# A change to a kernel

A Trainium2 kernel in raw Bass. Each change is traced through the code before it is run; then its result is given, and at the end why.

## The inputs

From the reference program:

~~~python
D_MODEL = 1024
BATCH = 1
SEQ = 256
DEPTH = 2
DEC_BATCH = 8
DEC_SEQ = 1
PAST_LEN = 1024
PAGE_SIZE = 128
HEAD_DIM = 64
DSWA_GROUPS = ((128, 1), (512, 4), (2048, 16))
HEADS_PER_GROUP = 2
A_HEADS = HEADS_PER_GROUP * len(DSWA_GROUPS)
A_WIDTH = A_HEADS * HEAD_DIM
A_OUT = HEADS_PER_GROUP * HEAD_DIM
CONV_WIDTH = 384
CONV_K = 3
C_HEADS = 4
C_DK = 64
C_DV = 64
C_WIDTH = C_HEADS * C_DK
CHUNK = 64
N_BRANCH = 3
D_FF = 4 * D_MODEL
ROPE_THETA = 10000.0
EPS = 1e-6
NEG_BIG = -1e30
LB_FLOOR = 1e-30
IN_COLS = 3 * A_WIDTH + 3 * CONV_WIDTH + 4 * C_WIDTH + N_BRANCH * D_MODEL
kernel_name = 'hybrid_dilated_conv_hgrn2_step'
_drawn_inputs = setup_inputs
def setup_inputs(seed: int = 0) -> dict:
    key = jax.random.key(seed)
    ks = jax.random.split(key, 24)
    d = D_MODEL
    def nrm(k, shape, scale=1.0):
        return jax.random.normal(k, shape, jnp.float32) * scale
    def kv_shape(win):
        return (DEPTH, DEC_BATCH, win, 2, HEADS_PER_GROUP, HEAD_DIM)
    return {
        'x_prompt': nrm(ks[0], (BATCH, SEQ, d)),
        'x_sample': nrm(ks[1], (DEC_BATCH, DEC_SEQ, d)),
        'cache_kv_w128': nrm(ks[2], kv_shape(DSWA_GROUPS[0][0])),
        'cache_kv_w512': nrm(ks[3], kv_shape(DSWA_GROUPS[1][0])),
        'cache_kv_w2048': nrm(ks[4], kv_shape(DSWA_GROUPS[2][0])),
        'state_conv': nrm(ks[5], (DEPTH, DEC_BATCH, CONV_K - 1, CONV_WIDTH)),
        'state_hgrn': nrm(ks[6], (DEPTH, DEC_BATCH, C_HEADS, C_DK, C_DV), 0.3),
        'w_in': nrm(ks[7], (DEPTH, d, IN_COLS), d ** -0.5),
        'b_gate': nrm(ks[8], (DEPTH, N_BRANCH * d), 0.1),
        'norm1': 1.0 + nrm(ks[9], (DEPTH, d), 0.05),
        'conv_w': nrm(ks[10], (DEPTH, CONV_K, CONV_WIDTH), CONV_K ** -0.5),
        'hgrn_lb': nrm(ks[11], (DEPTH, C_WIDTH), 0.5),
        'hgrn_norm': 1.0 + nrm(ks[12], (DEPTH, C_WIDTH), 0.05),
        'w_pa': nrm(ks[13], (DEPTH, A_OUT, d), A_OUT ** -0.5),
        'w_pb': nrm(ks[14], (DEPTH, CONV_WIDTH, d), CONV_WIDTH ** -0.5),
        'w_pc': nrm(ks[15], (DEPTH, C_WIDTH, d), C_WIDTH ** -0.5),
        'w_o': nrm(ks[16], (DEPTH, d, d), d ** -0.5),
        'norm2': 1.0 + nrm(ks[17], (DEPTH, d), 0.05),
        'w_up': nrm(ks[18], (DEPTH, d, D_FF), d ** -0.5),
        'w_down': nrm(ks[19], (DEPTH, D_FF, d), D_FF ** -0.5),
        'norm_f': 1.0 + nrm(ks[20], (d,), 0.05),
    }
def setup_inputs(seed=0):
    import zlib
    import numpy as np
    out = dict(_drawn_inputs(seed))
    spreads = {}
    factors = {'hgrn_norm': 2.861}
    for name, (base, spread) in spreads.items():
        noise = np.random.default_rng([zlib.crc32(name.encode()), seed]).standard_normal(out[name].shape)
        drawn = base * np.exp(spread * noise) if base else spread * noise
        out[name] = __import__('jax').numpy.asarray(drawn.astype(out[name].dtype))
    for name, factor in factors.items():
        out[name] = (out[name] * factor).astype(out[name].dtype)
    return out
~~~

## The kernel

This version passes the check below. Parts that the changes do not touch are left out, as marked.

~~~python
from contextlib import ExitStack
import numpy as np
import concourse.bass as bass
from concourse import mybir
F32 = mybir.dt.float32
F32R = mybir.dt.float32r
U32 = mybir.dt.uint32
ALU = mybir.AluOpType
ACT = mybir.ActivationFunctionType
AX_X = mybir.AxisListType.X
P = 128
D_MODEL, DEPTH, PROMPT, SAMPLES, PAST = 1024, 2, 256, 8, 1024
TOK = PROMPT + SAMPLES
KT = D_MODEL // P
HD = 64
HALF = P // 2
GROUPS = ((128, 1), (512, 4), (2048, 16))
NG = len(GROUPS)
BAND = 128
ROW_BLOCKS = 4
ROW_KEYS = ROW_BLOCKS * P
# ... lines 22 to 25 left out
NEG = -1e30
SCALE = HD ** -0.5
ROW = 2 * 2 * HD
CT_Q, CT_K, CT_V, CT_HB, CT_GB, CT_GC, CT_CQ, CT_CF, CT_CI, CT_CO, CT_GATE = 0, 3, 6, 9, 12, 15, 18, 20, 22, 24, 26
N_GATE = 24
# ... lines 31 to 37 stand in the diff
ALONE = 42
UNIT_KINDS = [("in", o) for o in range(ALONE)]
for _i in range(KT // 2):
    UNIT_KINDS += [("in", ALONE + 2 * _i), ("in", ALONE + 2 * _i + 1), ("br", 2 * _i), ("br", 2 * _i + 1)]
UNIT_OF = {kind: u for u, kind in enumerate(UNIT_KINDS)}
# ... lines 43 to 45 left out
LEVELS = [1, 2, 4, 8, 16, 32, 64, 128]
L_LAST, L_FOLD = 0, 2 * HALF
# ... lines 48 to 53 stand in the diff
    + [f"first levels {hp} {h}" for hp in range(2) for h in range(2)]
# ... lines 55 to 65 stand in the diff
TURN = {name: i for i, name in enumerate(TURNS)}
BANK_TURNS = [len(TURNS[b::4]) for b in range(4)]
# ... lines 68 to 74 stand in the diff
NCONST = 1064 + 128 + 36
def slot(l, u):
# ... lines 77 to 79 left out
def trunk(nc, io):
    with ExitStack() as ctx:
        def sb(name, shape, dt=F32, stack=ctx):
            return stack.enter_context(nc.sbuf_tensor(name, shape, dt))
        def sem(name):
            return ctx.enter_context(nc.semaphore(name))
# ... lines 86 to 109 left out
            kv_tm = sb("kv_tm", [P, 2, NG, 2, P], stack=early)
            kv_s = sb("kv_s", [SAMPLES, NG, 2, P], stack=early)
            q_s = sb("q_s", [SAMPLES, NG, P], stack=early)
            kg = sb("kg", [P, 2, TOK], stack=early)
# ... lines 114 to 125 left out
            s_rows = sb("s_rows", [2 * SAMPLES, NG * P + NG], stack=early)
            new_sc = sb("new_sc", [2 * SAMPLES, NG, SAMPLES], stack=early)
            s_stat = sb("s_stat", [2 * SAMPLES, 3], stack=early)
# ... lines 129 to 143 left out
                probs = sb("probs", [P, 2, 2, ROW_KEYS], stack=s)
# ... lines 145 to 164 left out
        kv_outer = gates[:, 0:4, :].rearrange("p a t -> p (a t)")[:, 0:SAMPLES * 2 * HD].rearrange(
            "p (b h v) -> p b h v", b=SAMPLES, h=2)
        swapped_qk = gates[:, 4:10, :]
# ... lines 168 to 177 left out
        def prompt_part(tile, g, part):
            first, step = (part * P, 1) if g == 0 else (part, 2)
            return tile[:, first:first + (P - 1) * step + 1:step]
# ... lines 181 to 183 left out
        cos = consts[:, K_COS:K_COS + TOK]
        sin = consts[:, K_SIN:K_SIN + TOK]
# ... lines 186 to 219 left out
        v_out, v_rows_in = sem("v_out"), sem("v_rows_in")
# ... lines 221 to 225 left out
        outer_ready = sem("outer_ready")
# ... lines 227 to 239 left out
        o_inv = sem("o_inv")
# ... lines 241 to 247 stand in the diff
        kv_tm_ready = sem("kv_tm_ready")
        kv_s_ready = sem("kv_s_ready")
# ... lines 250 to 254 left out
        weighed = sem("weighed")
# ... lines 256 to 259 left out
        s_scored, s_rows_ready, s_exped = sem("s_scored"), sem("s_rows_ready"), sem("s_exped")
# ... lines 261 to 280 left out
        def done(ins, name):
            ins.then_inc(bank_ready[TURN[name] % 4], 1)
# ... lines 283 to 286 left out
        def taken(ins, name):
            ins.then_inc(bank_taken[TURN[name] % 4], 1)
# ... lines 289 to 291 left out
        def wait_ends(eng):
            eng.sem_inc(waits_over, 1)
        def unit_done(eng, l, u):
            eng.wait_ge(w_used, l * UNITS + 4 + u + 1)
        def z_ready(eng, l, ct):
            eng.wait_ge(out_taken, l * OUTS + 4 + OUT_OF_CT[ct] + 1)
        def x_ready(eng, l, n, m=KT - 1):
            eng.wait_ge(out_taken, l * OUTS + 4 + (0, O_O + m + 1, O_DN + m + 1)[n])
        def stepper(eng, semaphore, l, total):
            count = [0]
            def step(ins):
                count[0] += 1
                ins.then_inc(semaphore, 1)
                eng.wait_ge(semaphore, l * total + count[0])
# ... lines 306 to 310 left out
        PIECES = [(0, slice(2 * i, 2 * i + 2)) for i in range(4)] + [(1, slice(4 * i, 4 * i + 4)) for i in range(2)]
# ... lines 312 to 337 left out
        def _(sp):
# ... lines 339 to 359 left out
            def store(dst, src, signal=stored):
                sp.dma_start(dst, src).then_inc(signal, 16)
# ... lines 362 to 372 left out
            for l in range(DEPTH):
# ... lines 374 to 376 left out
                for p in range(ALONE // 2):
                    if l or p:
                        pair(l, p + 1)
                    if not l and p == 1:
                        sp.dma_start(hlb[:, :, :], io["hlb"]).then_inc(hlb_in, 16)
                        sp.dma_start(par[:, :, 0:C_LB], io["params"]).then_inc(params_in, 16)
                    if p == 5:
# ... lines 384 to 386 left out
                        for h in range(2):
                            for hp in range(2):
                                sp.dma_start(state_s[h * HD:(h + 1) * HD, :, hp, :], hg[h, hp]).then_inc(state_in, 16)
                        sp.dma_start(conv_s[:, :, :, :], io["state_convT"][bass.ds(l, 1)].rearrange(
                            "l p j b s -> (l p) j b s")).then_inc(state_in, 16)
                    if p == 7:
                        for g, (win, dil) in enumerate(GROUPS):
                            n = min(BAND, PAST // dil)
                            rows = io[f"cache{g}"][bass.ds(l, 1)].rearrange("l b (n d) c -> n (l b) d c", d=dil)
                            sp.dma_start(k_cache[0:n, :, g, :], rows[BAND - n:BAND, :, 0, 0:P]).then_inc(keys_in, 16)
                    if p == 5:
                        sp.wait_ge(v_s_ready, l + 1)
                        sp.dma_start(io["v_scratch"], v_s[:, :, :].rearrange("b a c -> b (a c)")).then_inc(v_out, 16)
                    if p == 6:
                        sp.wait_ge(v_out, l * 16 + 16)
                        vs = io["v_scratch"].rearrange("b (hp h v) -> h b hp v", hp=2, h=2)
                        for h in range(2):
                            sp.dma_start(kv_outer[h * HD:(h + 1) * HD, :, :, :],
                                         vs[h].unsqueeze(0).to_broadcast([HD, SAMPLES, 2, HD])).then_inc(v_rows_in, 16)
# ... lines 406 to 409 left out
                    if p == 12:
                        sp.wait_ge(q_s_ready, l + 1)
                        sp.dma_start(io["q_scratch"], q_s[:, :, :].rearrange("p g c -> p (g c)")).then_inc(q_out, 16)
                    if p == 13:
                        sp.wait_ge(q_out, l * 16 + 16)
                        for i in range(2):
                            bs = slice(i * SAMPLES // 2, (i + 1) * SAMPLES // 2)
                            sp.dma_start(q_rows[:, bs, :, :].rearrange("p b g c -> p (b g c)"),
                                         io["q_scratch"][bs].rearrange("b c -> (b c)").unsqueeze(0).to_broadcast(
                                             [P, SAMPLES // 2 * NG * P])).then_inc(q_rows_in[i], 16)
                    if p == 14:
                        sp.wait_ge(state_p_ready, l + 1)
                        wait_ends(sp)
# ... lines 423 to 429 stand in the diff
                    if 14 <= p < 14 + NG:
                        sp.wait_ge(s_att_ready, l + 1)
                        g, dil = p - 14, GROUPS[p - 14][1]
                        n = min(BAND, PAST // dil)
                        rows = io[f"cache{g}"][bass.ds(l, 1)].rearrange("l b (n d) c -> n (l b) d c", d=dil)
                        sp.dma_start(v_cache[0:n, :, g, :], rows[BAND - n:BAND, :, 0, P:2 * P]).then_inc(
                            values_in, 16)
                    if p == 17:
                        sp.wait_ge(state_s_used, l + 1)
                        hg = io["hgs"][bass.ds(l, 1)].rearrange("l b (hp h) c v -> h hp c (l b) v", h=2)
# ... lines 440 to 457 stand in the diff
                        for g, (win, dil) in enumerate(GROUPS):
                            n = (win - PROMPT) * ROW // (P * ZW)
                            part = range(n)[(p - 17) * 4:(p - 17) * 4 + 4] if win > PROMPT else ()
                            if part:
                                sp.dma_start(
# ... lines 463 to 465 left out
                                    zeros[:, :].unsqueeze(1).to_broadcast([P, len(part), ZW])).then_inc(shifted, 16)
                        shift(l, 0, 2 * (p - 17), 0, 112)
                        shift(l, 0, 2 * (p - 17) + 1, 0, 112)
                    if p == 19:
                        for g, first in ((0, 112), (1, 496), (2, 2032)):
                            sp.dma_start(
# ... lines 472 to 477 stand in the diff
                              conv_new[:, :, :, :].rearrange("p j b s -> p (j b s)"))
                        store(io["convpT"][bass.ds(l, 1)].rearrange("l p j s -> (l p) j s"),
# ... lines 480 to 514 left out
        def _(pe):
# ... lines 516 to 561 left out
            def transposes(l, name, parts):
                bank = use_bank(pe, l, name)
                for col, src in parts:
                    k, n = src.shape[0], src.size() // src.shape[0]
                    mm = pe.transpose(bank[0:n, col:col + k], src, ident[0:k, 0:k])
                done(mm, name)
# ... lines 568 to 583 left out
            def level(l, i):
                pe.wait_ge(level_ready, l * 8 + i)
                banks = [use_bank(pe, l, f"level {i} {h}") for h in range(2)]
                for hp in range(2):
                    late = queries_of(i)[:, hp, :].rearrange("p (n s t) -> p n s t", s=2, t=LEVELS[i - 1])[:, :, 1, :]
                    for h in range(2):
                        rows = slice(h * HD, (h + 1) * HD)
                        mm = pe.matmul(banks[h][:, hp * P:hp * P + P], k_lv[rows, i % LV_SLOTS, hp, :], late[rows],
                                       start=True, stop=True)
                        if hp == 1:
                            done(mm, f"level {i} {h}")
            def scores(l, part):
                banks = [use_bank(pe, l, f"scores {h} {part}") for h in range(2)]
                for g in range(NG):
                    at, n = ((0, PROMPT), (PROMPT, P), (PROMPT + P, P))[g]
                    for h in range(2):
                        rows = slice(h * HD, (h + 1) * HD)
                        queries = prompt_part(z[rows, CT_Q + g, :], 1, part)
                        keys = z[rows, CT_K + g, 0:PROMPT] if g == 0 else prompt_part(z[rows, CT_K + g, :], g, part)
                        mm = pe.matmul(banks[h][:, at:at + n], queries, keys, start=True, stop=True)
                        if g == NG - 1:
                            done(mm, f"scores {h} {part}")
            def sample_states(l):
                pe.wait_ge(state_s_ready, l + 1)
                pe.wait_ge(q_wide_ready, l + 1)
                bank = use_bank(pe, l, "sample states")
                for part in range(4):
                    hp, bs = part // 2, slice(part % 2 * 4, part % 2 * 4 + 4)
                    mm = pe.matmul(bank[part * 32:part * 32 + 32, 0:4 * HD], q_wide[:, hp, part % 2, :], state_s[:, bs, hp, :],
                                   start=True, stop=True)
                done(mm, "sample states")
            def sample_rows(l):
                pe.wait_ge(state_rows_ready, l + 1)
                bank = use_bank(pe, l, "sample recurrence")
                for h in range(2):
                    c = K_SEL + h * 2 * SAMPLES
# ... lines 620 to 625 stand in the diff
                for part in range(2):
                    blocks = [(0, 0), (0, 1), (1, part), (2, part)]
                    for i, (g, keys) in enumerate(blocks):
                        for h in range(2):
                            rows = slice(h * HD, (h + 1) * HD)
# ... lines 631 to 644 left out
            def between(l, u):
                if u == 7:
                    pe.wait_ge(consts_in, 16)
                    z_ready(pe, l, CT_CI + 1)
                    pe.wait_ge(v_back_ready, l + 1)
                    transposes(l, "values T", [((tb * 2 + hp) * P, values_back[:, hp, :] if tb else z[:, CT_CI + hp, 0:P])
                                               for tb in range(2) for hp in range(2)])
# ... lines 652 to 662 stand in the diff
                    pe.wait_ge(v_tm_ready, l + 1)
                    bank = use_bank(pe, l, "recurrence")
                    for hp in range(2):
                        for h in range(2):
                            rows = slice(h * HD, (h + 1) * HD)
# ... lines 668 to 670 left out
                            pe.matmul(bank[rows, c + P:c + 2 * P], v_tm[:, 0, hp, rows], att_far[:, h, hp, :],
                                      start=True, stop=False)
                            mm = pe.matmul(bank[rows, c + P:c + 2 * P], v_tm[:, 1, hp, rows], att[:, h, hp * 2 + 1, :],
                                           start=False, stop=True)
                    done(mm, "recurrence")
                    pe.wait_ge(final_keys, l + 1)
                    transposes(l, "decayed keys T", [((tb * 2 + hp) * P, q_lv[:, 1, hp, tb * P:tb * P + P])
                                                     for tb in range(2) for hp in range(2)])
                if u == 19:
                    pe.wait_ge(k_tm_ready, l + 1)
                    bank = use_bank(pe, l, "state")
                    for hp in range(2):
                        for h in range(2):
                            rows = slice(h * HD, (h + 1) * HD)
# ... lines 685 to 687 left out
                    done(mm, "state")
                if u == 19:
                    pe.wait_ge(roped, l + 1)
                    transposes(l, "sample q T", [(g * P, z[:, CT_Q + g, PROMPT:TOK]) for g in range(NG)])
# ... lines 692 to 722 stand in the diff
                    bank = use_bank(pe, l, name)
                    for g in range(NG):
                        pe.transpose(bank[0:16, g * P:g * P + P], sc[:, g, :, :].rearrange("p b h -> p (b h)"), ident)
                    for g in range(NG):
                        c = NG * P + g * SAMPLES
# ... lines 728 to 733 stand in the diff
                    pe.wait_ge(s_probs, l + 1)
                    name = "sample probs T"
# ... lines 736 to 850 left out
        def _(act):
# ... lines 852 to 876 left out
            def copy_bank(l, name, dst, src_of, signal):
                bank = take(act, l, name)
                act.activation(dst, src_of(bank), ACT.Copy).then_inc(signal, 1)
            def between(l, u, step, freed):
# ... lines 881 to 889 left out
                if u == 6:
                    act.wait_ge(kg_ready, l + 1)
                    act.activation(first_back, kg[:, :, P:2 * P][:, :, ::-1], ACT.Copy).then_inc(keys_back, 1)
# ... lines 893 to 906 left out
                for at, i0, i1, c0, c1 in ((12, 0, 2, 0, 4), (13, 2, 4, 0, 4), (14, 0, 4, 4, 6)):
                    if u == at:
                        z_ready(act, l, CT_Q + c1 - 1)
                        for i in range(i0, i1):
# ... lines 911 to 917 stand in the diff
                        freed(f"level 8 {h}", far_ready, 2 * l + h + 1)
                if u == 18:
                    copy_bank(l, "decayed keys T", k_tm[:, :, :, :].rearrange("p t h c -> p (t h c)"),
                              lambda b: b[:, :], k_tm_ready)
                    freed("decayed keys T", k_tm_ready, l + 1)
                if u == 20:
                    act.wait_ge(states_stored, l * STATE_STORES * 16 + 16)
                    copy_bank(l, "state", state_p[:, :, :].rearrange("p h c -> p (h c)"),
                              lambda b: b[:, 0:2 * HD], state_p_ready)
                    freed("state", state_p_ready, l + 1)
                if u == 20:
                    act.wait_ge(stored, l * STORES * 16 + 16)
# ... lines 930 to 942 stand in the diff
                        freed(f"kv T {g}", kv_tm_ready, NG * l + g + 1)
                for at, part in ((23, 0), (25, 1)):
                    if u == at:
                        act.wait_ge(maxed, l * 2 + part + 1)
                        for h in range(2):
                            act.activation(probs[:, h, part, :], probs[:, h, part, :], ACT.Exp, bias=stat[:, h, part:part + 1],
                                           accum_out=stat[:, h, 2 + part:3 + part]).then_inc(exped, 1)
                for at, part in ((27, 0), (28, 1)):
                    if u == at:
                        act.wait_ge(probs_ready, l + 1)
# ... lines 953 to 974 stand in the diff
                    act.wait_ge(yc_ready, 2 * l + 2)
                    act.activation(y_hi[:, 4:6, :], o_c[:, :, :], ACT.Copy).then_inc(y_hi_ready, 1)
                if u == 38:
                    copy_bank(l, "sample attend", s_att[:, :], lambda b: b[:, 0:2 * P], s_att_ready)
# ... lines 979 to 984 left out
            act.dma_start(cur[:, C_G1:C_G1 + KT], io["gain0"]).then_inc(gain_in, 16)
# ... lines 986 to 990 left out
            for l in range(DEPTH):
                step, check_steps = stepper(act, act_step, l, ACT_STEPS)
                def freed(name, signal, value):
                    act.wait_ge(signal, value)
                    act.sem_inc(bank_taken[TURN[name] % 4], 1)
                if l == 0:
# ... lines 997 to 1004 left out
                    act.dma_start(consts[:, K_ID:NCONST], io["consts"][:, K_ID:NCONST]).then_inc(consts_in, 16)
                    act.dma_start(levels[:, :], io["levels"]).then_inc(levels_in, 16)
# ... lines 1007 to 1010 left out
                    act.activation(lb_tmp[:, 1:1 + DEPTH, :], lb_tmp[:, 1:1 + DEPTH, :], ACT.Exp).then_inc(lb_exp, 1)
                    act.dma_start(bands[:, :], io["bands"]).then_inc(bands_in, 16)
# ... lines 1013 to 1019 left out
                for u, (kind, n) in enumerate(UNIT_KINDS):
                    if u == 8:
                        act.wait_ge(layer_params, l + 1)
                    if kind == "in":
                        between(l, n, step, freed)
                        first, gates_done = gates_done, max(gates_done, min(3 * (n - 34), n - 26))
                        for g in range(first, gates_done):
                            act.wait_ge(out_taken, l * OUTS + 4 + 26 + g + 1)
                            act.activation(gates[:, g, :], gates[:, g, :], ACT.Sigmoid,
                                           bias=cur[:, C_BG + g:C_BG + g + 1]).then_inc(gates_ready, 1)
# ... lines 1030 to 1075 left out
        def _(dve):
# ... lines 1077 to 1134 left out
            for l in range(DEPTH):
# ... lines 1136 to 1163 left out
                def mask_level(i):
                    half = LEVELS[i - 1]
                    n = HALF // half
                    mask = levels[:, FOLD_AT[i]:FOLD_AT[i] + 4 * n].rearrange("p (a n) -> p a n", a=4)
                    mask = mask.unsqueeze(3).to_broadcast([P, 4, n, half])
                    for h in range(2):
                        bank = take(dve, l, f"level {i} {h}")
                        wait_ends(dve)
                        dst = att[:, h, :, :].rearrange("p a (n s t) -> p a n s t", s=2, t=half)[:, :, :, 1, :]
                        src = bank[:, 0:4 * HALF].rearrange("p (a n t) -> p a n t", a=4, n=n)
                        dve.copy_predicated(dst, mask.bitcast(U32), src).then_inc(masked, 1)
                    for h in range(2):
                        dve.wait_ge(masked, l * 20 + 8 + 2 * (i - 2) + h + 1)
                        dve.sem_inc(bank_taken[TURN[f"level {i} {h}"] % 4], 1)
# ... lines 1178 to 1186 left out
                def sample_sums(g):
                    dve.wait_ge(s_mult, l * NG + g + 1)
                    n = min(BAND, PAST // GROUPS[g][1])
                    ins = dve.tensor_reduce(sc[0:n, g, :, :],
                                            k_cache[0:n, :, g, :].rearrange("p b (h d) -> p b h d", h=2), AX_X, ALU.add)
                    if n < BAND:
                        ins = dve.memset(sc[n:BAND, g, :, :], NEG / SCALE)
                    return ins
# ... lines 1195 to 1199 left out
                def late_square(k, number):
# ... lines 1201 to 1204 left out
                    if k == KT - 1:
                        ins.then_inc(late_squares, 1)
# ... lines 1207 to 1226 left out
                for at, (kind, u) in enumerate(UNIT_KINDS):
# ... lines 1228 to 1247 left out
                    if u == 3:
# ... lines 1249 to 1254 left out
                        for hp in range(2):
# ... lines 1256 to 1259 left out
                            ins = dve.tensor_scalar(kg[:, hp, :], kg[:, hp, :], om, None, ALU.mult)
# ... lines 1261 to 1279 stand in the diff
                        dve.tensor_copy(o_c[:, :, 0:PROMPT], bank[:, :].rearrange("p (h t) -> p h t", h=2))\
# ... lines 1281 to 1293 stand in the diff
                        dve.wait_ge(o_ready, 2 * l + 2)
                        dve.sem_inc(bank_taken[TURN["sample recurrence"] % 4], 1)
# ... lines 1296 to 1307 stand in the diff
                        bank = take(dve, l, "attend")
                        dve.tensor_copy(y_a[:, 0:PROMPT].rearrange("p (n x) -> p x n", x=2),
# ... lines 1310 to 1316 stand in the diff
                            new_sc[:, :, :].rearrange("p g b -> p (g b)"), bank[0:16, NG * P:NG * P + NG * SAMPLES],
                            SCALE, diag, ALU.mult, ALU.mult))
# ... lines 1319 to 1325 stand in the diff
                        dve.tensor_tensor(new_sc[:, :, :], diag.rearrange("p (g b) -> p g b", g=NG),
                                          s_rows[:, NG * P:NG * P + NG].unsqueeze(2).to_broadcast([16, NG, SAMPLES]),
# ... lines 1328 to 1334 left out
                    if u == 36:
# ... lines 1336 to 1341 left out
                        dve.sem_inc(bank_taken[TURN["sample probs T"] % 4], 1)
# ... lines 1343 to 1349 left out
                    if u == 40:
                        bank = take(dve, l, "sample attend T")
                        for h in range(2):
                            rows = slice(h * HD, (h + 1) * HD)
                            own = bank[rows, 0:2 * P].rearrange("p (c j m) -> p c j m", c=2, j=4)[:, :, :, h]
                            ins = dve.tensor_tensor(y_a[rows, PROMPT:TOK].rearrange("p (c j) -> p c j", c=2), own,
                                                    ya_new[rows, :].rearrange("p (c j) -> p c j", c=2), ALU.add)
                        step(ins)
                        dve.sem_inc(bank_taken[TURN["sample attend T"] % 4], 1)
# ... lines 1359 to 1363 left out
                    if at > 0 and at != 3 and (l, at) != (0, 4):
# ... lines 1365 to 1371 stand in the diff
                                               ALU.mult))
                        dve.sem_inc(bank_taken[TURN["sample states"] % 4], 1)
# ... lines 1374 to 1382 stand in the diff
                step(dve.tensor_tensor(gated[:, s, 0, :], gated[:, s, 0, :], gated[:, s, 1, :], ALU.add))
# ... lines 1384 to 1402 left out
                with dve.Fori(0, FT // 4) as i:
                    for j in range(4):
# ... lines 1405 to 1411 left out
                        at = bass.ds(i * 4 + j, 1)
# ... lines 1413 to 1435 left out
            for k in range(0, KT, 2):
                dve.wait_ge(x_scaled, k + 2)
                dve.tensor_tensor(x[:, k:k + 2, :], (u_relu, a_full)[k // RING][:, k % RING:k % RING + 2, :],
                                  bank[:, 0:TOK].unsqueeze(1).to_broadcast([P, 2, TOK]), ALU.mult).then_inc(y_out, 1)
# ... lines 1440 to 1590 left out
    for head in range(2):
# ... lines 1592 to 1605 left out
    for part in range(4):
# ... lines 1607 to 1614 left out
    for part in range(2):
        q = part + 2 * np.arange(P)[:, None]
        for g, (win, dil) in enumerate(GROUPS):
# ... lines 1618 to 1623 left out
    keys = (p, P - 1 - p)
# ... lines 1625 to 1630 left out
def kernel(x_prompt, x_sample, cache_kv_w128, cache_kv_w512, cache_kv_w2048, state_conv, state_hgrn,
# ... lines 1632 to 1658 left out
    for g, (win, _) in enumerate(GROUPS):
# ... lines 1660 to 1662 left out
    io = {n: nc.dram_tensor(f"in_{n}", a.shape, mybir.dt.from_np(a.dtype), kind="ExternalInput").ap()
          for n, a in arrays.items()}
    io |= {n: nc.dram_tensor(f"out_{n}", s, F32, kind="ExternalOutput").ap() for n, s in outs.items()}
    io["v_scratch"] = nc.dram_tensor("v_scratch", (SAMPLES, 2 * P), F32, kind="Internal").ap()
    io["q_scratch"] = nc.dram_tensor("q_scratch", (SAMPLES, NG * P), F32, kind="Internal").ap()
# ... lines 1668 to 1671 left out
    kvp = [r[f"kvp{g}"].reshape(DEPTH, 1, win, 2, 2, HD) for g, (win, _) in enumerate(GROUPS)]
    kvs = [r[f"kvs{g}"].reshape(DEPTH, SAMPLES, win, 2, 2, HD) for g, (win, _) in enumerate(GROUPS)]
# ... lines 1674 to 1676 left out
~~~

## The check

Each version is built for the chip and then run in the instruction-level simulator with its race detector on. The run must end, and the outputs must be finite and agree with the reference within bounds. A version can fail by a data race, a semaphore race, a deadlock, NaN or inf, wrong values, a read of memory that it has not written, or a refusal by the build. The simulator fills memory that was never written with NaN and refuses most reads of bytes that still belong to an earlier tile. The race detector takes semaphore waits and drains, with what follows from them, as order. Queue order serves between TensorE's matmuls and transposes, except in the row-tile case below; on another engine it does not order a compute instruction's write after an earlier compute instruction's read, whatever the distance. It also counts as data races, when nothing orders them, two engines on one PSUM bank and 32-partition quadrant, reads included; two matmuls from different row tiles of one tiling mode into one bank and quadrant; and two Pool instructions in which different Q7 cores both read or both write the same 16 partitions, the cores being counted from each operand's start partition. A wait on an engine's compute instruction covers its earlier compute instructions. Most reads of SBUF or PSUM bytes last written under another tensor's name are refused, padding included.

## Change 1, to the kernel above

~~~diff
--- before.py
+++ after.py
@@ -31,7 +31,6 @@
 PAIR_ORDER = [10, 9, 11, 12, 0, 1, 2, 3, 4, 5, 6, 7, 8] + list(range(13, 25))
 CT_OF_OUT = [2 * c + h for c in PAIR_ORDER for h in range(2)]
 OUT_OF_CT = {ct: o for o, ct in enumerate(CT_OF_OUT)}
-KV0, SREC = 23, 25
 BRANCHES, BRANCH_GATE = ((1, 3), (4, 2), (0, 1)), (1, 2, 0)
 BT = 6
 U_IN, U_O, U_UP, U_DN, UNITS = 0, 58, 66, 98, 130
@@ -48,6 +47,7 @@
 FOLD_AT = {i: L_FOLD + 4 * sum(HALF // LEVELS[j - 1] for j in range(2, i)) for i in range(2, 9)}
 L_COLS = FOLD_AT[8]
 LV_SLOTS = 4
+LEVELS_AT = ((10, (2, 3)), (12, (4, 5)), (14, (6,)), (16, (7, 8)))
 TURNS = (
     ["norm1"]
     + ["values T", "sample values T"]
@@ -55,11 +55,11 @@
     + [f"level {i} {h}" for i in range(2, 9) for h in range(2)]
     + ["recurrence", "decayed keys T", "state"]
     + ["sample q T", "scores 0 0", "scores 1 0"]
-    + ["sample kv T 0", "sample kv T 1", "scores 0 1", "scores 1 1"]
-    + ["kv T 0", "sample states", "sample recurrence", "kv T 1", "kv T 2"]
-    + ["head norm 0", "head norm 1"]
+    + ["scores 0 1", "scores 1 1", "sample states", "sample kv T 0"]
+    + ["sample recurrence", "sample kv T 1", "kv T 0", "kv T 1"]
+    + ["head norm 0", "head norm 1", "sample scores T", "kv T 2"]
     + [f"probs T {i}" for i in range(4)]
-    + ["sample scores T", "attend", "sample probs T", "sample attend", "sample attend T"]
+    + ["attend", "sample probs T", "sample attend", "sample attend T"]
     + [f"branch {m} {j}" for m in range(KT) for j in range(3)]
     + ["norm2"]
 )
@@ -68,7 +68,7 @@
 OTHER_SIGNAL = {f"branch {m} 2" for m in range(KT)}
 READY_TURNS = [sum(name not in OTHER_SIGNAL for name in TURNS[b::4]) for b in range(4)]
 READY_INDEX = {name: sum(t not in OTHER_SIGNAL for t in TURNS[i % 4:i + 1:4]) for name, i in TURN.items()}
-DVE_STEPS, ACT_STEPS, POOL_STEPS = 22, 1, 71
+DVE_STEPS, ACT_STEPS, POOL_STEPS = 20, 1, 71
 ZW = 256
 C_G1, C_G2, C_BG, C_CW, C_HN, C_LB, C_OM, NPAR = 0, 8, 16, 40, 49, 51, 53, 55
 K_ONE, K_ID, K_REV, K_BLK, K_COS, K_SIN, K_DIAG, K_HSEL, K_OWN, K_SEL = 0, 128, 256, 384, 512, 776, 1040, 1064, 1192, 1196
@@ -241,7 +241,7 @@
         yc_ready = sem("yc_ready")
         halves_swapped = sem("halves_swapped")
         q_out, q_rows_in = sem("q_out"), [sem("q_rows_in0"), sem("q_rows_in1")]
-        roped = sem("roped")
+        roped, rope_parts = sem("roped"), sem("rope_parts")
         conv_in_ready = sem("conv_in_ready")
         yb_ready = sem("yb_ready")
         conv_new_ready = sem("conv_new_ready")
@@ -423,7 +423,9 @@
                         hg = io["hgp"][bass.ds(l, 1)].rearrange("l b (hp h) c v -> h c (l b hp) v", h=2)
                         for h in range(2):
                             store(hg[h], state_p[h * HD:(h + 1) * HD, :, :], states_stored)
+                    if p == 15:
                         sp.wait_ge(kv_s_ready, l * 2 + 2)
+                        wait_ends(sp)
                         for g, (win, dil) in enumerate(GROUPS):
                             store(io[f"kvs{g}"][bass.ds(l, 1), :, win - 1].rearrange("l b c -> (l b) c"),
                                   kv_s[:, g, :, :].rearrange("p a c -> p (a c)"))
@@ -440,18 +442,6 @@
                         for h in range(2):
                             for hp in range(2):
                                 store(hg[h, hp], state_s[h * HD:(h + 1) * HD, :, hp, :], states_stored)
-                    if p == 18:
-                        sp.wait_ge(kv_tm_ready, l * NG + NG)
-                        wait_ends(sp)
-                        for g, (win, dil) in enumerate(GROUPS):
-                            if g == 0:
-                                store(io[f"kvp{g}"][bass.ds(l, 1), 0].rearrange("l r c -> (l r) c"),
-                                      kv_tm[:, 1, g, :, :].rearrange("p a c -> p (a c)"))
-                                continue
-                            rows = io[f"kvp{g}"][bass.ds(l, 1), 0, win - PROMPT:win].rearrange(
-                                "l (n x) c -> x (l n) c", x=2)
-                            for x_ in range(2):
-                                store(rows[x_], kv_tm[:, x_, g, :, :].rearrange("p a c -> p (a c)"))
                     if p == 17:
                         sp.wait_ge(setup_done, 1)
                     if 17 <= p < 21:
@@ -472,6 +462,18 @@
                                 io[f"kvs{g}"][bass.ds(l, 1), :, first:first + 15].rearrange("l b r c -> (l b) (r c)"),
                                 io[f"cache{g}"][bass.ds(l, 1), :, first + 1:first + 16].rearrange(
                                     "l b r c -> (l b) (r c)")).then_inc(shifted, 16)
+                    if p == 19:
+                        sp.wait_ge(kv_tm_ready, l * NG + NG)
+                        wait_ends(sp)
+                        for g, (win, dil) in enumerate(GROUPS):
+                            if g == 0:
+                                store(io[f"kvp{g}"][bass.ds(l, 1), 0].rearrange("l r c -> (l r) c"),
+                                      kv_tm[:, 1, g, :, :].rearrange("p a c -> p (a c)"))
+                                continue
+                            rows = io[f"kvp{g}"][bass.ds(l, 1), 0, win - PROMPT:win].rearrange(
+                                "l (n x) c -> x (l n) c", x=2)
+                            for x_ in range(2):
+                                store(rows[x_], kv_tm[:, x_, g, :, :].rearrange("p a c -> p (a c)"))
                     if p == 20:
                         sp.wait_ge(conv_new_ready, l + 1)
                         store(io["convsT"][bass.ds(l, 1)].rearrange("l p j b s -> (l p) (j b s)"),
@@ -620,6 +622,11 @@
                     mm = pe.matmul(bank[h * HD:(h + 1) * HD, 0:2 * SAMPLES], state_rows,
                                    consts[:, c:c + 2 * SAMPLES], start=True, stop=True)
                 done(mm, "sample recurrence")
+            def sample_kvs(first, end):
+                return [z[:, (CT_K, CT_V)[i % 2] + i // 2, PROMPT:TOK] for i in range(first, end)]
+            def keys_values(l, g):
+                transposes(l, f"kv T {g}", [((part * 2 + kv) * P, prompt_part(z[:, (CT_K, CT_V)[kv] + g, :], g, part))
+                                            for part in range(2) for kv in range(2)])
             def attend(l):
                 pe.wait_ge(probs_t_ready, l * 4 + 4)
                 bank = use_bank(pe, l, "attend")
@@ -652,11 +659,10 @@
                     transposes(l, "sample values T", [(hp * P, z[:, CT_CI + hp, PROMPT:TOK]) for hp in range(2)])
                 if u == 8:
                     first_levels(l)
-                if u in (10, 12, 14):
-                    level(l, u - 8)
-                    level(l, u - 7)
-                if u == 15:
-                    level(l, 8)
+                for at, numbers in LEVELS_AT:
+                    if u == at:
+                        for i in numbers:
+                            level(l, i)
                 if u == 17:
                     pe.wait_ge(masked, l * 20 + 20)
                     pe.wait_ge(far_ready, 2 * l + 2)
@@ -692,31 +698,23 @@
                 if u == 19:
                     scores(l, 0)
                 if u == 21:
+                    scores(l, 1)
+                    sample_states(l)
                     z_ready(pe, l, CT_V + 2)
-                    kvs = [z[:, (CT_K, CT_V)[kv] + g, PROMPT:TOK] for g in range(NG) for kv in range(2)]
-                    transposes(l, "sample kv T 0", [(i * P, s) for i, s in enumerate(kvs[0:4])])
-                    transposes(l, "sample kv T 1", [(i * P, s) for i, s in enumerate(kvs[4:6])])
-                    scores(l, 1)
-                for at, g in ((KV0, 0), (28, 1), (28, 2)):
+                    transposes(l, "sample kv T 0", [(i * P, t) for i, t in enumerate(sample_kvs(0, 4))])
+                if u == 23:
+                    sample_rows(l)
+                    transposes(l, "sample kv T 1", [(i * P, t) for i, t in enumerate(sample_kvs(4, 6))])
+                for at, g in ((23, 0), (23, 1)):
                     if u == at:
-                        transposes(l, f"kv T {g}", [((part * 2 + kv) * P, prompt_part(z[:, (CT_K, CT_V)[kv] + g, :], g, part))
-                                                    for part in range(2) for kv in range(2)])
-                if u == KV0:
-                    sample_states(l)
-                if u == SREC:
-                    sample_rows(l)
-                if u == 28:
+                        keys_values(l, g)
+                if u == 30:
                     pe.wait_ge(o_sq_ready, l + 1)
                     for hp in range(2):
                         bank = use_bank(pe, l, f"head norm {hp}")
                         done(pe.matmul(bank[:, 0:TOK], blk, z[:, CT_CF + hp, :], start=True, stop=True),
                              f"head norm {hp}")
                 if u == 30:
-                    pe.wait_ge(weighed, l * 4 + 4)
-                    for i in range(4):
-                        transposes(l, f"probs T {i}", [(b * P, probs[:, i // 2, i % 2, b * P:b * P + P])
-                                                       for b in range(ROW_BLOCKS)])
-                if u == 32:
                     pe.wait_ge(s_scored, l + 1)
                     pe.wait_ge(q_heads_ready, l + 1)
                     name = "sample scores T"
@@ -728,6 +726,12 @@
                         mm = pe.matmul(bank[0:16, c:c + SAMPLES], q_heads[:, g, :, :].rearrange("p b h -> p (b h)"),
                                        z[:, CT_K + g, PROMPT:TOK], start=True, stop=True)
                     done(mm, name)
+                    keys_values(l, 2)
+                if u == 32:
+                    pe.wait_ge(weighed, l * 4 + 4)
+                    for i in range(4):
+                        transposes(l, f"probs T {i}", [(b * P, probs[:, i // 2, i % 2, b * P:b * P + P])
+                                                       for b in range(ROW_BLOCKS)])
                 if u == 35:
                     pe.wait_ge(kv_tm_ready, l * NG + NG)
                     attend(l)
@@ -911,7 +915,7 @@
                             own, other = (slice(n * HD // 2, (n + 1) * HD // 2) for n in (i, i ^ 1))
                             act.activation(swapped_qk[own, c0:c1, :], z[other, CT_Q + c0:CT_Q + c1, :], ACT.Copy)\
                                .then_inc(halves_swapped, 1)
-                if u == 16:
+                if u == 17:
                     for h in range(2):
                         copy_bank(l, f"level 8 {h}", att_far[:, h, :, :].rearrange("p a c -> p (a c)"),
                                   lambda b: b[:, 0:2 * P], far_ready)
@@ -930,13 +934,13 @@
                     copy_bank(l, "sample q T", q_s[:, :, :].rearrange("p g c -> p (g c)"),
                               lambda b: b[0:SAMPLES, 0:NG * P], q_s_ready)
                     freed("sample q T", q_s_ready, l + 1)
-                if u == 22:
-                    for i, gs in ((0, slice(0, 2)), (1, slice(2, 3))):
+                for at, i, gs in ((22, 0, slice(0, 2)), (24, 1, slice(2, 3))):
+                    if u == at:
                         n = 2 * P * (gs.stop - gs.start)
                         copy_bank(l, f"sample kv T {i}", kv_s[:, gs, :, :].rearrange("p g k c -> p (g k c)"),
                                   lambda b: b[0:SAMPLES, 0:n], kv_s_ready)
                         freed(f"sample kv T {i}", kv_s_ready, 2 * l + i + 1)
-                for at, g in ((KV0 + 1, 0), (29, 1), (29, 2)):
+                for at, g in ((24, 0), (24, 1), (31, 2)):
                     if u == at:
                         copy_bank(l, f"kv T {g}", kv_tm[:, :, g, :, :],
                                   lambda b: b[:, :].rearrange("p (t k c) -> p t k c", t=2, k=2), kv_tm_ready)
@@ -953,22 +957,22 @@
                         for h in range(2):
                             act.activation(probs[:, h, part, :], probs[:, h, part, :], ACT.Copy,
                                            scale=stat[:, h, part:part + 1]).then_inc(weighed, 1)
-                if u == 29:
+                if u == 31:
                     for hp in range(2):
                         copy = f"head norm {hp}"
                         bank = take(act, l, copy)
                         act.activation(z[:, CT_CI + hp, :], bank[:, 0:TOK], ACT.Sqrt, bias=eps[:, 0:1])\
                            .then_inc(o_std, 1)
                         freed(copy, o_std, 2 * l + hp + 1)
-                if u == 31:
+                if u == 32:
+                    act.wait_ge(s_rows_ready, l + 1)
+                    act.activation(s_rows[:, :], s_rows[:, :], ACT.Exp, bias=s_stat[:, 0:1],
+                                   accum_out=s_stat[:, 1:2]).then_inc(s_exped, 1)
+                if u == 33:
                     for i in range(4):
                         copy_bank(l, f"probs T {i}", probs_t[:, 4 * i:4 * i + 4, :].rearrange("p b c -> p (b c)"),
                                   lambda b: b[:, :], probs_t_ready)
                         freed(f"probs T {i}", probs_t_ready, l * 4 + i + 1)
-                if u == 34:
-                    act.wait_ge(s_rows_ready, l + 1)
-                    act.activation(s_rows[:, :], s_rows[:, :], ACT.Exp, bias=s_stat[:, 0:1],
-                                   accum_out=s_stat[:, 1:2]).then_inc(s_exped, 1)
                 if u == 37:
                     act.wait_ge(yb_ready, l + 1)
                     act.activation(y_hi[:, 1:4, :], z[:, CT_GB:CT_GB + 3, :], ACT.Copy).then_inc(y_hi_ready, 1)
@@ -1261,19 +1265,16 @@
                         step(ins)
                         dve.sem_inc(decays, 1)
                         dve.sem_inc(kg_ready, 1)
-                    if u == 15:
-                        dve.wait_ge(halves_swapped, l * 8 + 8)
-                        step(dve.tensor_tensor(swapped_qk, swapped_qk, sin.unsqueeze(1).to_broadcast([P, 6, TOK]), ALU.mult))
-                    if u == 16:
-                        step(dve.tensor_tensor(z[:, CT_Q:CT_V, :], z[:, CT_Q:CT_V, :],
-                                               cos.unsqueeze(1).to_broadcast([P, 6, TOK]), ALU.mult))
+                    for turn, tile, table, t0, t1 in ((14, swapped_qk, sin, 0, 4), (15, z[:, CT_Q:CT_V, :], cos, 0, 4),
+                                                      (15, swapped_qk, sin, 4, 6), (16, z[:, CT_Q:CT_V, :], cos, 4, 6)):
+                        if u == turn:
+                            dve.wait_ge(halves_swapped, l * 8 + (4 if t0 == 0 else 8))
+                            dve.tensor_tensor(tile[:, t0:t1, :], tile[:, t0:t1, :],
+                                              table.unsqueeze(1).to_broadcast([P, t1 - t0, TOK]), ALU.mult)\
+                               .then_inc(rope_parts, 1)
                     if u == 17:
+                        dve.wait_ge(rope_parts, l * 4 + 4)
                         dve.tensor_tensor(z[:, CT_Q:CT_V, :], z[:, CT_Q:CT_V, :], swapped_qk, ALU.add).then_inc(roped, 1)
-                    if u == 19:
-                        dve.wait_ge(v_rows_in, (l * 2 + 2) * 16)
-                        ks = kg[:, :, PROMPT:TOK].rearrange("p h b -> p b h")
-                        dve.tensor_tensor(kv_outer, kv_outer, ks.unsqueeze(3).to_broadcast([P, SAMPLES, 2, HD]), ALU.mult)\
-                           .then_inc(outer_ready, 1)
                     if u == 18:
                         bank = take(dve, l, "recurrence")
                         dve.wait_ge(silu_ready, l + 1)
@@ -1281,13 +1282,17 @@
                            .then_inc(o_ready, 1)
                         dve.wait_ge(o_ready, 2 * l + 1)
                         dve.sem_inc(bank_taken[TURN["recurrence"] % 4], 1)
+                        dve.wait_ge(v_rows_in, (l * 2 + 2) * 16)
+                        ks = kg[:, :, PROMPT:TOK].rearrange("p h b -> p b h")
+                        dve.tensor_tensor(kv_outer, kv_outer, ks.unsqueeze(3).to_broadcast([P, SAMPLES, 2, HD]), ALU.mult)\
+                           .then_inc(outer_ready, 1)
                     if u == 20:
                         dve.wait_ge(bands_in, 16)
                         dve.wait_ge(k_tm_ready, l + 1)
                         mask_scores(0)
                     if u == 22:
                         mask_scores(1)
-                    if u == SREC + 1:
+                    if u == 24:
                         bank = take(dve, l, "sample recurrence")
                         dve.tensor_copy(o_c[:, :, PROMPT:TOK],
                                         bank[:, 0:2 * SAMPLES].rearrange("p (h t) -> p h t", h=2)).then_inc(o_ready, 1)
@@ -1296,12 +1301,12 @@
                     if u == 26:
                         dve.wait_ge(exped, l * 4 + 4)
                         dve.reciprocal(stat[:, :, 0:2], stat[:, :, 2:4]).then_inc(probs_ready, 1)
-                    if 27 <= u < 27 + NG:
-                        ins = sample_sums(u - 27)
-                        if u == 26 + NG:
+                    if 26 <= u < 26 + NG:
+                        ins = sample_sums(u - 26)
+                        if u == 25 + NG:
                             ins.then_inc(s_scored, 1)
-                    if u in (30, 31):
-                        hp = u - 30
+                    if u in (32, 33):
+                        hp = u - 32
                         dve.wait_ge(o_std, 2 * l + hp + 1)
                         dve.reciprocal(z[:, CT_CI + hp, :], z[:, CT_CI + hp, :]).then_inc(o_inv, 1)
                     if u == 36:
@@ -1310,7 +1315,7 @@
                                         bank[:, 0:PROMPT].rearrange("p (x n) -> p x n", x=2)).then_inc(ya_ready, 1)
                         dve.wait_ge(ya_ready, 2 * l + 1)
                         dve.sem_inc(bank_taken[TURN["attend"] % 4], 1)
-                    if u == 33:
+                    if u == 31:
                         bank = take(dve, l, "sample scores T")
                         dve.tensor_scalar(s_rows[:, 0:NG * P], bank[0:16, 0:NG * P], SCALE, None, ALU.mult)
                         step(dve.scalar_tensor_tensor(
@@ -1319,7 +1324,7 @@
                         dve.sem_inc(bank_taken[TURN["sample scores T"] % 4], 1)
                         step(dve.reduce_sum(s_rows[:, NG * P:NG * P + NG], new_sc[:, :, :], AX_X))
                         dve.reduce_max(s_stat[:, 0:1], s_rows[:, :], AX_X, negate=True).then_inc(s_rows_ready, 1)
-                    if u == 34:
+                    if u == 32:
                         dve.wait_ge(s_exped, l + 1)
                         step(dve.reciprocal(s_stat[:, 2:3], s_stat[:, 1:2]))
                         step(dve.tensor_scalar(s_rows[:, :], s_rows[:, :], s_stat[:, 2:3], None, ALU.mult))
@@ -1365,7 +1370,7 @@
                         split_lo(l, at + 3, BT if at + 3 < U_O and UNIT_KINDS[at + 3][0] == "br" else KT)
                     if u == 8:
                         mask_first_levels()
-                    if u == KV0:
+                    if u == 21:
                         bank = take(dve, l, "sample states")
                         own = consts[:, K_OWN:K_OWN + 4].unsqueeze(2).to_broadcast([P, 4, HD])
                         step(dve.tensor_tensor(own_states, bank[:, 0:4 * HD].rearrange("p (b v) -> p b v", b=4), own,
@@ -1374,9 +1379,11 @@
                         dve.sem_inc(state_s_used, 1)
                         dve.reduce_sum(state_rows, own_states.rearrange("p b v -> p v b"), AX_X)\
                            .then_inc(state_rows_ready, 1)
-                    if u in (10, 12, 14):
-                        mask_level(u - 8)
-                        mask_level(u - 7)
+                    for turn, numbers in LEVELS_AT:
+                        if u == turn:
+                            for i in numbers:
+                                if i < 8:
+                                    mask_level(i)
                 s = (KT - 1) % 2
                 for j in range(3):
                     after_taken(dve, l, f"branch {KT - 1} {j}")
~~~

### Trace

1. Hunks in order.
   - The constants `KV0` and `SREC` go and `LEVELS_AT` arrives.
   - `TURNS` is permuted, so names move between the four PSUM banks (index mod 4).
   - `DVE_STEPS` goes 22 to 20, and semaphore `rope_parts` is new.
   - SP: the `kvs` last-row stores move p 14 to 15 with an added `wait_ends(sp)`; the `kvp` stores move p 18 to 19.
   - PE: helpers `sample_kvs` and `keys_values` are added. Levels 7 and 8 run at u 16, the sample turns at 21 and 23, kv T 0 and 1 at 23. Head norm, sample scores and kv T 2 run at 30, probs T at 32.
   - ACT: level 8 at 17, sample kv T at 22 and 24, kv T at 24, 24, 31. Head norm at 31, sample exp at 32, probs T at 33.
   - DVE: rope is split in four over u 14 to 16, and `kv_outer` moves to 18. Sample recurrence goes to 24, sums to 26-28, reciprocals to 32-33. Sample scores are at 31, normalising at 32, sample states at 21, level masks by `LEVELS_AT`.

2. Does the PE use banks in `TURNS` order? Number the turns from a = "sample q T": a+1 scores 0 0, a+2 scores 1 0, a+3 scores 0 1, a+4 scores 1 1, a+5 sample states, a+6 sample kv T 0, a+7 sample recurrence, a+8 sample kv T 1, a+9 kv T 0, a+10 kv T 1, a+11 and a+12 head norm, a+13 sample scores T, a+14 kv T 2, a+15..a+18 probs T, a+19 attend. PE issues a..a+2 at 19, a+3..a+6 at 21, a+7..a+10 at 23, a+11..a+14 at 30, a+15..a+18 at 32, a+19 at 35. Order agrees. The old segment has 4+4+5+2+4+1 = 20 names before "sample probs T", and so has the new one (4+4+4+4+4), so later turns keep their banks.

3. Can a turn wait on a release that comes later? Each needs the turn four earlier.
   - a+3 needs "state" (ACT 20); a+4 needs sample q T (ACT copy after PE 19).
   - a+5 and a+6 need scores 0 0 and 1 0 (DVE 20).
   - a+7 and a+8 need scores 0 1 and 1 1 (DVE 22); a+9 needs sample states (DVE 21).
   - a+10 needs sample kv T 0 (ACT 22).
   - a+11 needs sample recurrence (DVE 24); a+12 needs sample kv T 1, a+13 kv T 0, a+14 kv T 1 (all ACT 24).
   - a+15 and a+16 need head norm (ACT 31), a+17 sample scores (DVE 31), a+18 kv T 2 (ACT 31).
   - a+19 needs probs T 0 (ACT 33).

   All releasers lie before the claim or at a unit that needs nothing from it.

4. ACT u 31 takes kv T 2 before head norm, as the code lists it first. Is that backwards? PE reaches kv T 2 after a+11..a+13, whose needs are all released by DVE and ACT 24. The four turns sit in four distinct banks, so no release is owed in between. It closes on `freed` order: `kv_tm_ready` reaches 3l+1, 3l+2 at u 24, then 3l+3 at u 31.

5. Levels. PE: u 10 (2,3), 12 (4,5), 14 (6), 16 (7,8). DVE masks 2..7 by the same table and skips 8; `masked` values are tied to i, so the order 2..7 gives 8+1..8+12 = 20. Level 7 needs level 5 taken (DVE 12), level 8 needs level 6 (DVE 14). ACT copies level 8 at 17. PE at 17 waits `masked` 20 and `far_ready` 2l+2; neither producer waits on "recurrence". Recurrence needs level 7 0 taken (DVE 16). No cycle.

6. Rope. ACT increments `halves_swapped` 2 at u 12, 2 at u 13, 4 at u 14: totals 2, 4, 8.
   - DVE 14 waits l*8+4 and writes `swapped_qk[:, 0:4]`, the columns just filled.
   - DVE 15 multiplies `z` columns 0:4 by cos; ACT's reads of these are covered by the same 4.
   - Columns 4:6 wait for 8.
   - Four increments give l*4+4 for DVE 17, which waits on exactly that before the add. This covers both same-engine reads-after-writes, which, by the Trainium skill's VectorE page, AWS's compiler treats as needing a semaphore.

   Only ACT increments one and only DVE the other, so no semaphore race. Two `step` calls vanish, matching 22 to 20.

7. `kv_outer` at DVE 18 still waits `v_rows_in` at (2l+2)*16 before its in-place multiply, and `outer_ready` follows. The DMA for it is issued at p 6, so no loop forms. Moving it after the recurrence block adds only a wait on PE 17.

8. Sample states at PE 21 wait `state_s_ready` and `q_wide_ready`. Could their producer need something after PE 21? `outer_ready` now comes at DVE 18 and precedes it. The queue that writes `state_s` and `q_wide` is left out, so its neighbouring waits cannot be read. DVE 21 then takes the bank, with `step` before the reduce, and `state_rows_ready` feeds PE 23. DVE 22's masks follow PE's scores 0 1, issued earlier at 21. The buffers of `own_states` and `state_rows` are defined in left-out lines.

9. Sample recurrence: DVE 24 writes `o_c[..., PROMPT:TOK]`, `o_ready` 2l+2, release. PE 30 waits `o_sq_ready`, produced from that; fine.

10. Sample scores chain. `sample_sums` 0..2 run at u 26..28, `s_scored` on the last (25+3 = 28), before PE 30. DVE 31 takes sample scores T and signals `s_rows_ready`; ACT 32 exps; DVE 32 waits `s_exped`. In DVE 32 the reciprocal first waits `o_std` 2l+1, from ACT 31, ahead of ACT 32. No circle. `q_heads_ready` is now wanted at PE 30, ahead of the `o_inv` work; its writer is left out, so a queue placing it after `o_inv` cannot be excluded by reading.

11. SP. At p 15 it waits `kv_s_ready` 2l+2, from ACT 24; `pair(l, p + 1)` was issued first, so weights reach unit 33 and ACT 24 is reachable. At p 19 the wait for `kv_tm_ready` 3l+3 needs ACT 31, likewise reachable. Does an early store upset ACT's u 20 wait on `stored` at l*STORES*16+16? The layer's first kvs store follows ACT 24, after that wait, and the number of stores is unchanged. The added `wait_ends` only increments `waits_over`, which no printed line waits on.

12. Buffer lifetime: `kv_tm` and `kv_s` in layer 1 are rewritten after the same `stored` wait, which counts every store of layer 0 that signals `stored`, the moved ones included. `z` K and V columns read at PE 30 are finished before attend, and no printed line writes them between 17 and 30. New names are used only through existing tensors: `sample_kvs` gives 4 then 2 slices in g, kv order, matching `kv_s[:, 0:2]` and `[:, 2:3]`. `z_ready(pe, l, CT_V + 2)` precedes them.

13. Weighing: bank order, counts and stepper totals all agree. The riskiest new access is the early sample states turn on its new bank, closed by `use_bank` after DVE 20's release and by `state_s_ready`, which now follows DVE 18. The residual risk is a deadlock through the unprinted queue that supplies `q_wide` and `q_heads`; nothing printed shows it. The forecast is a pass.

Verdict before the run: it passes the check (chance of passing: 78 in 100).

### Result

The version passed the check. It also gave the right result on a Trainium2 chip.

## Why change 1 passed

A near version failed with a data race:

~~~text
RaceCondition: Single-core race (core 0)
READ(z) without proper synchronization with prior op WRITE(z) which is DVE instruction #101, but this READ is only synchronized with DVE instructions through #99.
Prior Instruction I-7637 : DVE TensorTensor wait:S[rope_parts]>=4 out=[dt.float32@z_set:[[6864, 128], [1, 1584]]] in=[dt.float32@z_set:[[6864, 128], [1, 1584]], dt.float32@gates_set+1056:[[6336, 128], [1, 1584]]] op=AluOpType.add  update:S[roped]++1
[cut]
~~~

From that version to this one (the hunks that bear on the fault; 7 others are left out):

~~~diff
--- before.py
+++ after.py
@@ -621,4 +623,9 @@
                                    consts[:, c:c + 2 * SAMPLES], start=True, stop=True)
                 done(mm, "sample recurrence")
+            def sample_kvs(first, end):
+                return [z[:, (CT_K, CT_V)[i % 2] + i // 2, PROMPT:TOK] for i in range(first, end)]
+            def keys_values(l, g):
+                transposes(l, f"kv T {g}", [((part * 2 + kv) * P, prompt_part(z[:, (CT_K, CT_V)[kv] + g, :], g, part))
+                                            for part in range(2) for kv in range(2)])
             def attend(l):
                 pe.wait_ge(probs_t_ready, l * 4 + 4)
@@ -676,9 +683,4 @@
                     transposes(l, "decayed keys T", [((tb * 2 + hp) * P, q_lv[:, 1, hp, tb * P:tb * P + P])
                                                      for tb in range(2) for hp in range(2)])
-                if u == 17:
-                    z_ready(pe, l, CT_V + 2)
-                    kvs = [z[:, (CT_K, CT_V)[kv] + g, PROMPT:TOK] for g in range(NG) for kv in range(2)]
-                    transposes(l, "sample kv T 0", [(i * P, s) for i, s in enumerate(kvs[0:4])])
-                    transposes(l, "sample kv T 1", [(i * P, s) for i, s in enumerate(kvs[4:6])])
                 if u == 19:
                     pe.wait_ge(k_tm_ready, l + 1)
@@ -699,10 +701,12 @@
                     scores(l, 1)
                     sample_states(l)
+                    z_ready(pe, l, CT_V + 2)
+                    transposes(l, "sample kv T 0", [(i * P, t) for i, t in enumerate(sample_kvs(0, 4))])
                 if u == 23:
                     sample_rows(l)
-                for at, g in ((21, 0), (23, 1), (23, 2)):
+                    transposes(l, "sample kv T 1", [(i * P, t) for i, t in enumerate(sample_kvs(4, 6))])
+                for at, g in ((23, 0), (23, 1)):
                     if u == at:
-                        transposes(l, f"kv T {g}", [((part * 2 + kv) * P, prompt_part(z[:, (CT_K, CT_V)[kv] + g, :], g, part))
-                                                    for part in range(2) for kv in range(2)])
+                        keys_values(l, g)
                 if u == 30:
                     pe.wait_ge(o_sq_ready, l + 1)
~~~

The place where this could most easily break is the PE's read of the rotated keys. At DVE `u == 17` the add writes `z[:, CT_Q:CT_V, :]`, queries and keys, and increments `roped`. The sample kv transposes read `z[:, CT_K + g, PROMPT:TOK]`. `z_ready(pe, l, CT_V + 2)` waits on `out_taken` only up to the evacuation at DVE `u == 16`, which comes before that add, so it says nothing about that add.

What keeps the read right is `pe.wait_ge(roped, l + 1)` in the PE's `u == 19` block. The passing version issues "sample kv T 0" at `u == 21` and "sample kv T 1" at `u == 23`, after that wait in the PE's program. The version before change 1 had both at 21, under the same wait.

The near version issued both at PE `u == 17`, before the `roped` wait. Its message names the write: I-7637, the add with `update:S[roped]++1`, DVE #101, against a read of `z` ordered only through #99. The reader is not named; likely it is the key transpose of "sample kv T 0".

The deciding rule comes from the check and the message: a cross-engine read needs a semaphore wait covering the write. The Trainium skill's overview says likewise that engines synchronize only through semaphores. The chip run was also right.

The trace in hindsight. The forecast was right, but no step closed the deciding read. Step 6 follows rope inside DVE. Step 12 offers "`z_ready(pe, l, CT_V + 2)` precedes them", which does not cover the add; `pe.wait_ge(roped, l + 1)` is never named.

Step 2 is false in "4+4+5+2+4+1 = 20": the old segment is 3+4+5+2+4+2 = 20, and the new one is 3+4+4+4+4+1 = 20, not "4+4+4+4+4"; the totals stand. Step 7 is false in "adds only a wait on PE 17": `kv_outer` stood at `u == 19`, already behind the recurrence block at 18, so the move adds no wait.

Steps 8 and 10 left the suppliers of `q_wide` and `q_heads` open; the pass settles that doubt for deadlock. Steps 9, 11 and 12 rested on left-out lines for `o_sq_ready`, `pair` and `STORES`.

To carry over. When a PE read of a tensor updated in place moves to another unit, check that it still follows the wait on the last writer's semaphore (here `roped`), since a wait for the data's first arrival (`z_ready`) does not cover the later update.
